# A change to a kernel

A Trainium2 kernel in Tile. Each change is traced through the code before it is run; then its result is given, and at the end why.

## The inputs

From the reference program:

~~~python
D_MODEL = 1024
BATCH = 1
SEQ = 256
DEPTH = 2
PLE_DIM = 256
EPS = 1e-6
CHUNK = 64
ROPE_THETA = 10000.0
RET_HEADS = 4
RET_DK = 128
RET_DV = 256
RET_QK = RET_HEADS * RET_DK
RET_V = RET_HEADS * RET_DV
GDN_HEADS = 8
GDN_DK = 128
GDN_DV = 128
GDN_QK = GDN_HEADS * GDN_DK
GDN_V = GDN_HEADS * GDN_DV
GDN_CONV_DIM = 2 * GDN_QK + GDN_V
CONV_WIDTH = 4
D_FF = 2816
N_EXPERTS = 8
TOP_K = 2
D_FF_EXPERT = 1408
N_DENSE = (DEPTH + 1) // 2
N_MOE = DEPTH // 2
OFF_RQ = RET_QK
OFF_RK = OFF_RQ + RET_QK
OFF_RV = OFF_RK + RET_V
OFF_RG = OFF_RV + RET_V
OFF_GQKV = OFF_RG + GDN_CONV_DIM
OFF_GZ = OFF_GQKV + GDN_V
OFF_GA = OFF_GZ + GDN_HEADS
OFF_GB = OFF_GA + GDN_HEADS
OFF_MG_RET = OFF_GB + D_MODEL
D_IN = OFF_MG_RET + D_MODEL
SPLIT_IDX = (OFF_RQ, OFF_RK, OFF_RV, OFF_RG, OFF_GQKV, OFF_GZ, OFF_GA, OFF_GB, OFF_MG_RET)
D_FF_2 = 4 * D_MODEL
NEG_BIG = -1e30
M_HEADS = 4
M_DIM = D_MODEL // 16
M_WIDTH = M_HEADS * M_DIM
M_CONV = 4
M_CHUNK = 128
A_HEADS = 4
Q_BLOCK = 128
def setup_inputs(seed=0):
    out = dict(first_inputs(seed))
    for name, value in second_inputs(seed + 1).items():
        if name != "x":
            out[name + "_2"] = value
    return out
def setup_inputs(seed=0):
    import zlib
    import numpy as np
    out = dict(_drawn_inputs(seed))
    spreads = {}
    factors = {'norm_ple': 8.0,
     'mlstm_norm_g_2': 8.0,
     'diff_q_norm_g_2': 5.569,
     'diff_k_norm_g_2': 5.584,
     'diff_subln_g_2': 4.465,
     'hgrn_lb_param_2': 2.857,
     'hgrn_norm_g_2': 8.0,
     'norm2_g_2': 2.724}
    for name, (base, spread) in spreads.items():
        noise = np.random.default_rng([zlib.crc32(name.encode()), seed]).standard_normal(out[name].shape)
        drawn = base * np.exp(spread * noise) if base else spread * noise
        out[name] = __import__('jax').numpy.asarray(drawn.astype(out[name].dtype))
    for name, factor in factors.items():
        out[name] = (out[name] * factor).astype(out[name].dtype)
    return out
~~~

## The kernel

This version passes the check below. Parts that the changes do not touch are left out, as marked.

~~~python
import math
from contextlib import ExitStack
import numpy as np
import concourse.bass as bass
import concourse.tile as tile
from concourse import mybir
from concourse._compat import with_exitstack
F32 = mybir.dt.float32
F32R = mybir.dt.float32r
I32 = mybir.dt.int32
BF16 = mybir.dt.bfloat16
AF = mybir.ActivationFunctionType
OP = mybir.AluOpType
AX = mybir.AxisListType
PSUM = bass.MemoryType.PSUM
DRAM = bass.MemoryType.DRAM
D = 1024
T = 256
EPS = 1e-6
def _cols(lo, hi, w=256):
    return [(0, 8, c, w) for c in range(lo, hi, w)]
def _plan():
# ... lines 23 to 39 left out
PLAN = _plan()
def _pack(w, pieces):
    out = []
    for k0, nk, c0, n in pieces:
        b = w[k0 * 128:(k0 + nk) * 128, c0:c0 + n].reshape(nk, 128, n).transpose(1, 0, 2)
        out.append(np.ascontiguousarray(b).reshape(-1))
    return np.concatenate(out)
def _offsets(pieces):
    off, o = {}, 0
    for k0, nk, c0, n in pieces:
        off[k0, c0] = (o, nk, n)
        o += nk * n * 128
    return off
def _consts():
# ... lines 54 to 83 left out
    c["slots"] = np.tile(np.arange(128), (128, 1))
    c["first"] = np.tile(8 - np.arange(8), (128, 1))
# ... lines 86 to 91 left out
CONSTS = _consts()
GROUPS = {
# ... lines 94 to 99 left out
FIRST = ("V0 gt c0 c1 c2 c3 q0 u R0 R1 r0 k0 V1 r1 q1 v0 L q2 q3 v1 v2 m0 "
# ... lines 101 to 103 left out
SECOND = ("hqf aq mvo ak av s s s a s s s a a s a mqk m a m m m hig m s m s a hout m",
          "hqf mvo ak s aq s s av a s s a a s s a a mqk m m m s hig s m m m a hout m")
ROWS = ([f"{n}.{l}" for l in range(2) for n in ("norm_mix", "ret_gn", "norm_ffn", "norm_ple")] + ["norm_final"]
        + [f"{n}.{l}" for l in range(2) for n in ("norm1_g_2", "norm2_g_2")])
class Split:
    def __init__(self, hi, lo):
        self.hi, self.lo = hi, lo
class Tiles:
    def __init__(self, t):
        self.t = t
# ... lines 114 to 126 left out
class Kernel:
    def __init__(self, ctx, tc, A, out):
        self.ctx, self.tc, self.nc, self.A, self.out = ctx, tc, tc.nc, A, out
        p = lambda name, **k: ctx.enter_context(tc.tile_pool(name=name, **k))
# ... lines 131 to 133 left out
        self.wp.tile([128, 16], F32, name="shift", bufs=1)
# ... lines 135 to 137 left out
        self.nm = p("nm", bufs=2)
# ... lines 139 to 147 left out
        self.h = [self.hp.tile([128, D], F32, name=f"h{t}") for t in range(2)]
# ... lines 149 to 154 left out
        self.one1 = self.cst.tile([128, 1], F32, name="one1")
        nc.vector.memset(self.one1, 1.0)
        self.ones = self.cst.tile([128, 128], F32, name="ones")
        nc.vector.memset(self.ones, 1.0)
        self.idb, self.negb, self.nidb = (self.cst.tile([128, 128], BF16, name=n) for n in ("idb", "negb", "nidb"))
# ... lines 160 to 162 left out
    def consts(self, group, pool, queue=None):
        names = GROUPS[group]
        ct = pool.tile([128, sum(CONSTS[k].shape[1] for k in names)], F32, name="c_" + group, bufs=1)
        (queue or self.nc.gpsimd).dma_start(ct, self.A["c_" + group])
        o = 0
        for k in names:
            w = CONSTS[k].shape[1]
            self.c[k] = ct[:, o:o + w]
            o += w
    def piece(self, w, k0, c0, pool=None):
        name = w.split(".")[0]
        if name not in self.off:
            self.off[name] = _offsets(PLAN[name])
        o, nk, n = self.off[name][k0, c0]
        src = self.A[w]
        m = nk * n
        nc = self.nc
        raw = self.ahead.pop((w, k0, c0), None)
        if raw is None:
            if pool is not None:
                raw = pool.tile([128, m], F32, name=f"ahead{c0}")
            elif self.raw is None or self.turn == 0:
                raw = self.wp.tile([128, 2080], F32, name="wraw", bufs=2)
            else:
                raw = self.raw.tile([128, 2048], F32, name="xraw")
            self.turn ^= 1
            nc.sync.dma_start(raw[:, :m], bass.AP(tensor=src.tensor, offset=src.offset + o, ap=[[m, 128], [1, m]]))
        if pool is not None:
            self.ahead[w, k0, c0] = raw
            return
        hs, ls = [], []
        half = max(nk // 2, 1)
        for i in range(nk // half):
            hi = self.wp.tile([128, 1088], F32R, name="whi", bufs=4)
            lo = self.wp.tile([128, 1088], F32R, name="wlo", bufs=4)
            s = slice(i * half * n, (i + 1) * half * n)
            mm = half * n
            nc.scalar.activation(hi[:, :mm], raw[:, s], AF.Copy)
            nc.vector.tensor_tensor(lo[:, :mm], raw[:, s], hi[:, :mm], OP.subtract)
            h3 = hi[:, :mm].rearrange("p (k n) -> p k n", k=half)
            l3 = lo[:, :mm].rearrange("p (k n) -> p k n", k=half)
            for j in range(half):
                hs.append(h3[:, j, :])
                ls.append(l3[:, j, :])
        return hs, ls
    def bank(self, tag="acc", bufs=None):
        return self.ps.tile([128, 512], F32, name=tag, tag=tag, bufs=bufs or 4)
    def gemm_tok(self, x, wt, o, tok, k0=0, start=True, stop=True, passes=(0, 1, 2)):
        nc = self.nc
        hs, ls = wt
        n = len(hs)
        ts = slice(tok * 128, (tok + 1) * 128)
        for j in range(n):
            for i in passes:
                a, b = ((x.hi, hs), (x.lo, hs), (x.hi, ls))[i]
                nc.tensor.matmul(o, a[:, k0 + j, ts], b[j], start=start and i == 0 and j == 0,
                                 stop=stop and i == 2 and j == n - 1)
    def gemm_b(self, x, w, c0, cb, width=256, n=2, tt=False):
        ps = [self.bank("acc") for _ in range(2)]
# ... lines 222 to 236 left out
    def gemm_a(self, x, wt, ps, first=False):
        hs, ls = wt
        N = len(hs)
# ... lines 240 to 249 left out
    def new_split(self):
        hi = self.up.tile([128, 8 * T + 64], F32R, name="uhi")
        lo = self.up.tile([128, 8 * T + 64], F32R, name="ulo")
        return Split(Tiles(hi), Tiles(lo))
    def tsplit(self, src, x, t, nk=8, k0=0, scale=None):
        nc = self.nc
        for b in range(0, nk, 4):
            m = min(4, nk - b)
            ps = self.bank("sm")
            for j in range(m):
                nc.tensor.transpose(ps[:, j * 128:(j + 1) * 128], src[:, (b + j) * 128:(b + j + 1) * 128], self.ident)
            p3 = ps[:, :m * 128].rearrange("p (k n) -> p k n", k=m)
            if k0 + b == 4 and m == 4 and isinstance(x.hi, Tiles):
                p3 = ps[:, :512].rearrange("p (a k n) -> p a k n", a=2, k=2)
            ks, ts = slice(k0 + b, k0 + b + m), slice(t * 128, (t + 1) * 128)
            if scale is None:
                nc.scalar.activation(x.hi[:, ks, ts], p3, AF.Copy)
                nc.vector.tensor_tensor(x.lo[:, ks, ts], p3, x.hi[:, ks, ts], OP.subtract)
            else:
                nc.scalar.activation(x.hi[:, ks, ts], p3, AF.Copy, scale=scale)
                for d in range(2) if len(p3.shape) == 4 else (slice(None),):
                    i = (slice(None), d)
                    nc.vector.scalar_tensor_tensor(x.lo[:, ks, ts][i], p3[i], scale, x.hi[:, ks, ts][i], op0=OP.mult,
                                                   op1=OP.subtract)
    def t4(self):
        return self.nm.tile([128, D], F32, name="t4")
    def load_row(self, name, queue):
        src = self.A[name]
        self.rows[name] = self.nm.tile([128, D], F32, name="row")
        queue.dma_start(self.rows[name], bass.AP(tensor=src.tensor, offset=src.offset, ap=[[0, 128], [1, D]]))
    def row(self, name, queue=None):
        for n in ROWS[ROWS.index(name):][:2]:
            if n not in self.rows:
                self.load_row(n, queue or self.nc.gpsimd)
        return self.rows[name]
    def rsqrt(self, x, n, scale=1.0, eps=EPS, name="rq"):
        nc = self.nc
        tl = lambda i: self.sm.tile([128, n], F32, name=f"{name}{i}_{n}", bufs=4 if n == 1 else 2)
# ... lines 288 to 301 left out
    def mean_sq(self, x, sq=None):
        nc = self.nc
        if sq is None:
            sq = self.t4()
        ss = [self.sm.tile([128, 1], F32, name=f"ss{i}") for i in range(2)]
        for i in range(2):
            cs = slice(i * 512, (i + 1) * 512)
            nc.scalar.activation(sq[:, cs], x[:, cs], AF.Square, scale=1.0 / 32.0, accum_out=ss[i])
        nc.vector.tensor_tensor(ss[0], ss[0], ss[1], OP.add)
        return ss[0]
    def rms(self, t, g, out=None):
        nc = self.nc
        rs = self.rsqrt(self.mean_sq(self.h[t]), 1)
        xn = self.t4() if out is None else out
        for i in range(2):
            cs = slice(i * 512, (i + 1) * 512)
            nc.vector.scalar_tensor_tensor(xn[:, cs], self.h[t][:, cs], rs, g[:, cs], op0=OP.mult, op1=OP.mult)
        return xn
    def norm_t(self, g):
        u = self.new_split()
        for t in range(2):
            self.tsplit(self.rms(t, g), u, t)
        return u
    def norm_later(self, g, rs, xs=None, sq=(None, None), mid=None):
        nc = self.nc
        u = self.new_split()
        for t in range(2):
            x = self.t4()
            if xs is not None:
                xs.append(x)
            for i in range(2):
                cs = slice(i * 512, (i + 1) * 512)
                nc.vector.tensor_tensor(x[:, cs], self.h[t][:, cs], g[:, cs], OP.mult)
                self.tsplit(x[:, cs], u, t, nk=4, k0=4 * i)
            if mid and t == 0:
                mid()
        for t in range(2):
            rs.append(self.rsqrt(self.mean_sq(self.h[t], sq[t]), 1))
        return u
    def along_tokens(self, rs, dg=None, rsT=None):
        nc = self.nc
        if rsT is None:
            rsT = self.mp.tile([128, T], F32, name="rsT", bufs=1)
        if dg is None:
            dg = self.mp.tile([128, T], F32, name="dg", bufs=1)
# ... lines 347 to 353 left out
    def norm_twice(self, g0, g1, rs):
        nc = self.nc
        u = self.new_split()
        for t in range(2):
# ... lines 358 to 369 left out
            rs.append(self.sm.tile([128, 1], F32, name="r01", bufs=2))
            nc.vector.tensor_tensor(rs[t], r0, r1, OP.mult)
        return u
    def mixer(self, l):
        nc, tc = self.nc, self.tc
        with ExitStack() as cx:
            p = lambda name, **k: cx.enter_context(tc.tile_pool(name=name, **k))
            self.mp = p(f"mix{l}", bufs=2)
            self.n2 = 4
            self._mixer(l)
    def t2(self, name):
        return self.mp.tile([128, 512], F32, name=name, tag="t2", bufs=self.n2)
    def _mixer(self, l):
        nc, mp, c = self.nc, self.mp, self.c
        W = f"w_in.{l}"
        one = lambda shape, name, tag=None: mp.tile(shape, F32, name=name, tag=tag or name, bufs=1)
# ... lines 386 to 396 left out
        def loads(q):
            for i, n in enumerate(("a_log", "dt_bias")):
                s = self.A[f"{n}.{l}"]
                q.dma_start(gr[:, i * 8:(i + 1) * 8], bass.AP(tensor=s.tensor, offset=s.offset, ap=[[0, 128], [1, 8]]))
            q.dma_start(convw, self.A[f"conv_w.{l}"])
            s = self.A[f"gdn_gn.{l}"]
            q.dma_start(gdngn, bass.AP(tensor=s.tensor, offset=s.offset, ap=[[1, 128], [1, 1]]))
            self.consts("mixer", mp, q)
        def factors():
            for t in range(2):
                nc.vector.tensor_scalar(rh[t], rs[t], 0.5, None, op0=OP.mult)
                for n in ("cos", "sin"):
                    cs = c[n][:, t * 128:(t + 1) * 128]
                    nc.vector.tensor_scalar(cs, cs, rs[t], None, op0=OP.mult)
            st["rsT"] = self.along_tokens(rs, self.t2("dg"), self.t4()[:, 0:T])
# ... lines 412 to 416 left out
        def gates():
            def cb(t, ps):
                nc.vector.tensor_scalar(gx[:, t, :], ps[:, :8], rs[t], None, op0=OP.mult)
                nc.scalar.activation(beta[:, t * 8:(t + 1) * 8], ps[:, 8:16], AF.Tanh, scale=rh[t])
                nc.scalar.activation(m1[:, t, :242], ps[:, 16:258], AF.Tanh, scale=rh[t])
            self.gemm_b(u, W, 7168, cb, 258, 1)
            st["G"] = self.gates(gx, beta, gr, [g4(f"em{t}", f"e{t}") for t in range(2)])
        hT = {nm: [g4(f"{nm}{t}", f"{nm}{t}") for t in range(2)] for nm in "kqv"}
        qss = one([128, 16], "qss")
        def conv(nm, i):
            G = st["G"]
# ... lines 428 to 492 left out
        def ret_v(i):
            def cb(t, ps):
                nc.scalar.activation(rv[:, t, i * 512:(i + 1) * 512], ps, AF.Copy, scale=rs[t])
            self.gemm_b(u, W, 1024 + i * 512, cb, tt=i == 0 and l == 1)
        def ret(h):
            pS = self.bank("sm")
            nc.tensor.matmul(pS[:, 0:256], rT["k"][:, h, 0:128], rT["q"][:, h, :], start=True, stop=True)
            nc.tensor.matmul(pS[:, 256:384], rT["k"][:, h, 128:256], rT["q"][:, h, 128:256], start=True, stop=True)
            S = self.t2("S")
# ... lines 502 to 510 left out
            for t in range(2):
                bs = self.sm.tile([128, 6], F32, name="bst")
# ... lines 513 to 523 left out
        def ret_gate(i):
            if i == 0:
                st["yr"], st["rgn"] = self.new_split(), self.row(f"ret_gn.{l}")
            def cb(t, ps):
                cs = slice(i * 512, (i + 1) * 512)
                g = self.t2("g")
                nc.scalar.activation(g, ps, AF.Silu, scale=rs[t])
                nc.vector.tensor_tensor(g, g, st["rgn"][:, cs], OP.mult)
                nc.vector.tensor_tensor(ry[:, t, cs], ry[:, t, cs], g, OP.mult)
                self.tsplit(ry[:, t, cs], st["yr"], t, nk=4, k0=4 * i)
            self.gemm_b(u, W, 2048 + i * 512, cb)
        def merge(i):
            if "mg" not in st:
                st["mg"] = t8("mg", "xa")
            a, w = 242 + 258 * i, 258
            b = a + w
            def cb(t, ps):
                if a < 1024:
                    e = min(b, 1024)
                    nc.scalar.activation(m1[:, t, a:e], ps[:, :e - a], AF.Tanh, scale=rh[t])
                if b > 1024:
                    s = max(a, 1024)
                    nc.scalar.activation(st["mg"][:, t, s - 1024:b - 1024], ps[:, s - a:w], AF.Tanh, scale=rh[t])
            self.gemm_b(u, W, 7168 + 16 + a, cb, 258, 1)
        def br_ret(i):
            def cb(t, ps):
                cs = slice(i * 512, (i + 1) * 512)
                nc.vector.scalar_tensor_tensor(m1[:, t, cs], m1[:, t, cs], 1.0, ps, op0=OP.add, op1=OP.mult)
            self.gemm_b(st["yr"], f"w_br_ret.{l}", i * 512, cb)
        def gdn_gate(i):
            if i == 0:
                st["gz"] = t8("gz", "xb")
            def cb(t, ps):
                nc.scalar.activation(st["gz"][:, t, i * 512:(i + 1) * 512], ps, AF.Silu, scale=rs[t])
            self.gemm_b(u, W, 6144 + i * 512, cb)
        def gdn(step):
            if "go" not in st:
                st["go"] = self.gdn_out(st["G"], hT, g4)
            return next(st["go"], None)
        def gated(t):
            if t == 0:
                st["yg"] = self.new_split()
            o = st["G"]["o"][t]
            nc.vector.tensor_tensor(o, o, st["gz"][:, t, :], OP.mult)
            self.tsplit(o, st["yg"], t, scale=gdngn)
        steps = dict(gt=gates, u=lambda: self.gdn_u(st["G"], hT["k"], g4), L=lambda: self.gdn_lanes(st["G"]),
                     k0=lambda: self.gdn_k0(st["G"], hT["k"], g4), lv=lambda: self.gdn_levels(st["G"]))
        for name, f in dict(k=lambda i: conv("k", i), q=lambda i: conv("q", i), v=lambda i: conv("v", i),
                            R=lambda i: rope("qk"[i]), V=ret_v, r=ret, g=ret_gate, m=merge, b=br_ret, z=gdn_gate,
# ... lines 573 to 575 left out
        for i, step in enumerate(FIRST[l].split()):
            steps[step]()
            if i == 0 and l == 0:
                loads(nc.sync)
                self.row("norm_mix.0", nc.sync)
            if i == 0 and l == 1:
                factors()
        xm = self.new_split()
# ... lines 584 to 586 left out
            def cb(t, ps, i=i):
                cs = slice(i * 512, (i + 1) * 512)
                nc.vector.scalar_tensor_tensor(m[t][:, cs], mg[:, t, cs], 1.0, ps, op0=OP.add, op1=OP.mult)
                nc.vector.tensor_tensor(m[t][:, cs], m[t][:, cs], m1[:, t, cs], OP.add)
                self.tsplit(m[t][:, cs], xm, t, nk=4, k0=4 * i, scale=0.5)
            self.gemm_b(st["yg"], f"w_br_gdn.{l}", i * 512, cb)
        for i in range(2):
            def cb(t, ps, i=i):
                cs = slice(i * 512, (i + 1) * 512)
                nc.vector.tensor_tensor(self.h[t][:, cs], self.h[t][:, cs], ps, OP.add)
            self.gemm_b(xm, f"w_out.{l}", i * 512, cb, tt=i == 1)
    def gemm_down(self, x, w, k, acc, start, stop, k0=0):
        self.down_tok(x, self.piece(w, k, 0), acc, (0, 1), start, stop, k0)
    def down_tok(self, x, wt, acc, ts, start, stop, k0=0):
        hs, ls = wt
        width = 512 if isinstance(x.hi, Tiles) else 256
        for t in ts:
            for n in range(0, 1024, width):
                a, b = n % 512, n % 512 + width
                self.gemm_tok(x, ([q[:, n:n + width] for q in hs], [q[:, n:n + width] for q in ls]),
                              acc[t][n // 512][:, a:b], t, k0=k0, start=start and not a, stop=stop and b == 512)
    def last_downs(self, w, parts, acc, scale=None):
        wts = [self.piece(w, k, 0) for _, k, _ in parts]
        for t in range(2):
            for i, (x, _, k0) in enumerate(parts):
                self.down_tok(x, wts[i], acc, (t,), False, i == 1, k0)
            for n in range(2):
                ns = slice(n * 512, (n + 1) * 512)
                h = self.h[t][:, ns]
                if scale is None:
                    self.nc.vector.tensor_tensor(h, h, acc[t][n], OP.add)
                else:
                    self.nc.vector.scalar_tensor_tensor(h, acc[t][n], scale[t], h, op0=OP.mult, op1=OP.add)
    def ple_table(self, l, pt=None):
        nc = self.nc
        if pt is None:
            pt = self.pp.tile([128, 2, T], F32, name="pT", bufs=1)
        nc.gpsimd.dma_start(pt, self.A[f"p.{l}"])
        hi = self.pp.tile([128, 2, T], F32R, name="pThi", bufs=1)
        lo = self.pp.tile([128, 2, T], F32R, name="pTlo", bufs=1)
# ... lines 627 to 629 left out
        ple = self.pp.tile([128, 2, D], F32, name="ple", bufs=1)
        hs, ls = self.piece(f"w_ple.{l}", 0, 0)
        def part(t, n):
            ns = slice(n * 512, (n + 1) * 512)
            ps = self.bank("sm")
            self.gemm_tok(x, ([a[:, ns] for a in hs], [a[:, ns] for a in ls]), ps, t)
            nc.scalar.activation(ple[:, t, ns], ps, AF.Copy)
        return ple, [lambda t=t, n=n: part(t, n) for t in range(2) for n in range(2)]
    def ple(self, l, ple):
# ... lines 639 to 641 left out
        half = self.sm.tile([128, 2], F32, name="half", bufs=1)
# ... lines 643 to 645 left out
            def cb(t, ps, i=i):
                cs = slice(i * 512, (i + 1) * 512)
                g = self.t2("pg")
                nc.scalar.activation(g, ps, AF.Tanh, scale=half[:, t:t + 1])
                nc.vector.scalar_tensor_tensor(g, g, 1.0, ple[:, t, cs], op0=OP.add, op1=OP.mult)
                nc.vector.scalar_tensor_tensor(self.h[t][:, cs], g, 0.5, self.h[t][:, cs], op0=OP.mult, op1=OP.add)
            self.gemm_b(u, f"w_ple_gate.{l}", i * 512, cb, tt=True)
    def ffn(self):
        nc = self.nc
        with self.tc.tile_pool(name="pl0", bufs=1) as self.pp, self.tc.tile_pool(name="ffn", bufs=2) as self.mp:
            rs = []
            ple, parts = self.ple_table(0)
            u = self.norm_later(self.row("norm_ffn.0"), rs, mid=lambda: (parts[0](), parts[1]()))
            for f in parts[2:]:
                f()
# ... lines 661 to 663 left out
            for i in range(11):
                ps = []
                for w in ("ffn_w_gate", "ffn_w_up"):
                    wt = self.piece(w, 0, i * 256)
                    ps.append(self.bank("sm"))
                    self.gemm_a(u, wt, ps[-1], i == 0 and len(ps) == 1)
                    if down:
                        down()
# ... lines 672 to 677 left out
                hi = self.mp.tile([128, 2, T], F32R, name="hhi", bufs=3)
                lo = self.mp.tile([128, 2, T], F32R, name="hlo", bufs=3)
# ... lines 680 to 689 left out
        yield
    def final_norm(self):
        with self.tc.tile_pool(name="fin", bufs=2) as self.mp:
            g = self.row("norm_final")
            for t in range(2):
                self.rms(t, g, self.h[t])
    def moe(self):
        nc = self.nc
        with self.tc.tile_pool(name="pl1", bufs=1) as self.pp:
            with self.tc.tile_pool(name="moe", bufs=2) as self.mp, self.tc.tile_pool(name="xraw", bufs=2) as self.raw:
                self._moe()
            self.raw = None
            yield
            with self.tc.tile_pool(name="plg", bufs=2) as self.mp:
                self.ple(1, self.ple1)
        yield
    def _moe(self):
        nc, mp, c = self.nc, self.mp, self.c
        one = lambda shape, name, dt=F32: mp.tile(shape, dt, name=name, bufs=1)
        self.consts("moe", mp)
        rt = one([128, 8, 8], "router")
        nc.gpsimd.dma_start(rt, self.A["router"])
        rhi, rlo = one([128, 8, 8], "rhi", F32R), one([128, 8, 8], "rlo", F32R)
        nc.vector.tensor_copy(rhi, rt)
        nc.vector.tensor_tensor(rlo, rt, rhi, OP.subtract)
        rs, xn = [], []
        uk = [(one([128, D], f"ukh{t}", F32R), one([128, D], f"ukl{t}", F32R)) for t in range(2)]
        self.ple1, parts = self.ple_table(
            1, mp.tile([128, 1408], F32, name="pT", tag="hh", bufs=1)[:, 0:2 * T].rearrange("p (k n) -> p k n", k=2))
        parts[0]()
        u = self.norm_later(self.row("norm_ffn.1"), rs, xn, [lo for _, lo in uk])
        for f in parts[1:3]:
            f()
        lg, lT = one([128, 2, 8], "lg"), mp.tile([128, 1408], F32, name="lT", tag="hh", bufs=1)[0:8, 0:T]
        pl, pt = self.bank("acc"), self.bank("sm")
        for t in range(2):
            ts = slice(t * 128, (t + 1) * 128)
            n = 0
            for a, b in ((u.hi, rhi), (u.hi, rlo), (u.lo, rhi)):
                for j in range(8):
                    nc.tensor.matmul(pl[0:8, ts], b[:, j, :], a[:, j, ts], start=n == 0, stop=n == 23)
                    n += 1
        nc.vector.tensor_copy(lT, pl[0:8, :T])
        for t in range(2):
            nc.tensor.transpose(pt[:, t * 8:(t + 1) * 8], lT[:, t * 128:(t + 1) * 128], self.ident[0:8, 0:8])
            nc.vector.tensor_scalar(lg[:, t, :], pt[:, t * 8:(t + 1) * 8], rs[t], None, op0=OP.mult)
        for t in range(2):
            hi, lo = uk[t]
            nc.scalar.activation(hi, xn[t], AF.Copy)
            nc.vector.tensor_tensor(lo, xn[t], hi, OP.subtract)
        first = c["first"][:, None, :].to_broadcast([128, 2, 8])
        mx, oh = [one([128, 2], f"mx{i}") for i in range(2)], [one([128, 2, 8], f"oh{i}") for i in range(2)]
        w, wm = one([128, 2, 8], "w"), one([128, 2], "wm")
        bc = lambda x: x[:, :, None].to_broadcast([128, 2, 8])
        for i in range(2):
            nc.vector.tensor_reduce(mx[i], lg, axis=AX.X, op=OP.max)
            nc.vector.tensor_tensor(w, lg, bc(mx[i]), OP.is_equal)
            nc.vector.tensor_tensor(w, w, first, OP.mult)
            nc.vector.tensor_reduce(wm, w, axis=AX.X, op=OP.max)
            nc.vector.tensor_tensor(oh[i], w, bc(wm), OP.is_equal)
            if i == 0:
                nc.vector.scalar_tensor_tensor(lg, oh[0], -3e38, lg, op0=OP.mult, op1=OP.add)
        sel = one([128, 2, 8], "sel")
        nc.vector.tensor_tensor(sel, oh[0], oh[1], OP.add)
        pp = self.bank("sm")
        nc.tensor.matmul(pp[:, 0:16], c["tri"], sel.rearrange("p t e -> p (t e)"), start=True, stop=True)
        nc.tensor.matmul(pp[:, 16:32], self.ones, sel.rearrange("p t e -> p (t e)"), start=True, stop=True)
        parts[3]()
        e, gw = one([128, 2], "e"), one([128, 2, 8], "gw")
        nc.vector.tensor_tensor(e, mx[1], mx[0], OP.subtract)
        nc.scalar.activation(e, e, AF.Exp)
        r = one([128, 2], "r")
        nc.vector.tensor_scalar(r, e, 1.0, None, op0=OP.add)
        nc.vector.reciprocal(r, r)
        nc.vector.tensor_tensor(e, e, r, OP.mult)
        nc.vector.tensor_tensor(gw, oh[0], bc(r), OP.mult)
        nc.vector.tensor_tensor(w, oh[1], bc(e), OP.mult)
        nc.vector.tensor_tensor(gw, gw, w, OP.add)
        rhl = one([128, 2, 2], "rhl", F32R)
        for t in range(2):
            nc.vector.tensor_copy(rhl[:, t, 0:1], rs[t])
            nc.vector.tensor_tensor(rhl[:, t, 1:2], rs[t], rhl[:, t, 0:1], OP.subtract)
        ghl = one([128, 2, 8, 2], "ghl", F32R)
        nc.vector.tensor_copy(ghl[:, :, :, 0], gw)
        nc.vector.tensor_tensor(ghl[:, :, :, 1], gw, ghl[:, :, :, 0], OP.subtract)
        pos, cnt = one([128, 2, 8], "pos"), one([128, 8], "cnt")
        tot = one([128, 2, 8], "tot")
        nc.vector.tensor_copy(tot, pp[:, 16:32].rearrange("p (t e) -> p t e", t=2))
        nc.vector.tensor_copy(pos, pp[:, 0:16].rearrange("p (t e) -> p t e", t=2))
        nc.vector.tensor_tensor(pos[:, 1, :], pos[:, 1, :], tot[:, 0, :], OP.add)
        nc.vector.tensor_tensor(cnt, tot[:, 0, :], tot[:, 1, :], OP.add)
        nc.vector.tensor_tensor(pos, pos, sel, OP.mult)
        self.experts(uk, pos, ghl, rhl, 0)
        most, mosti = one([128, 1], "most"), one([128, 1], "mosti", I32)
        nc.vector.tensor_reduce(most, cnt, axis=AX.X, op=OP.max)
        nc.vector.tensor_copy(mosti, most)
        self.piece("w_ple_gate.1", 0, 0, self.pp)
        n = nc.values_load(mosti[0:1, 0:1], min_val=0, max_val=256)
        with self.tc.If(n > 128):
            self.experts(uk, pos, ghl, rhl, 1)
    def experts(self, uk, pos, ghl, rhl, s):
        nc, mp, c = self.nc, self.mp, self.c
        ps1 = mp.tile([128, 16], F32, name="ps1", bufs=1)
        nc.vector.tensor_scalar(ps1, pos.rearrange("p t e -> p (t e)"), -1.0 - 128 * s, None, op0=OP.add)
        x = self.gather(uk, pos, ghl, rhl, ps1, 0)
        scatter = None
        for e0 in range(0, 8, 2):
            xe, gs, PT = x
            out = []
            for e in range(2):
                hh = mp.tile([128, 1408], F32, name="hh", tag="hh", bufs=1)
                for i in range(4):
                    if i == 2 and e == 0 and scatter:
                        scatter()
                    ps = []
                    for w in ("exp_w_gate", "exp_w_up"):
                        ps.append(self.bank("acc"))
                        for k in (0, 4):
                            wt = self.piece(f"{w}.{e0 + e}", k, i * 352)
                            self.gemm_tok(xe, wt, ps[-1][:, :352], e, k0=k, start=k == 0, stop=k == 4)
                    cs = slice(i * 352, (i + 1) * 352)
                    nc.scalar.activation(hh[:, cs], ps[0][:, :352], AF.Silu, scale=gs[e][:, 1:2])
                    nc.vector.scalar_tensor_tensor(hh[:, cs], ps[1][:, :352], gs[e][:, 1:2], hh[:, cs], op0=OP.mult, op1=OP.mult)
                hT = Split(mp.tile([128, 11, 128], F32R, name="hThi", bufs=1), mp.tile([128, 11, 128], F32R, name="hTlo", bufs=1))
                self.tsplit(hh, hT, 0, nk=11)
                if e == 0 and e0 < 6:
                    x = self.gather(uk, pos, ghl, rhl, ps1, e0 + 2)
                py = [self.bank("acc") for _ in range(2)]
                for k in range(0, 11, 2):
                    hs, ls = self.piece(f"exp_w_down.{e0 + e}", k, 0)
                    for n in range(2):
                        ns = slice(n * 512, (n + 1) * 512)
                        self.gemm_tok(hT, ([a[:, ns] for a in hs], [a[:, ns] for a in ls]), py[n], 0, k0=k, start=k == 0,
                                      stop=k == 10)
                y = Split(mp.tile([128, D], F32R, name="yhi"), mp.tile([128, D], F32R, name="ylo"))
                for n in range(2):
                    ns = slice(n * 512, (n + 1) * 512)
                    nc.scalar.activation(y.hi[:, ns], py[n], AF.Copy, scale=gs[e][:, 0:1])
                    nc.vector.scalar_tensor_tensor(y.lo[:, ns], py[n], gs[e][:, 0:1], y.hi[:, ns], op0=OP.mult,
                                                   op1=OP.subtract)
                out.append(y)
            def scatter(PT=PT, out=out):
                for t in range(2):
                    for n in range(2):
                        ns = slice(n * 512, (n + 1) * 512)
                        po = self.bank("sm")
                        i = 0
                        for e in range(2):
                            for y in (out[e].hi, out[e].lo):
                                nc.tensor.matmul(po, PT[:, e, t * 128:(t + 1) * 128], y[:, ns], start=i == 0, stop=i == 3)
                                i += 1
                        nc.vector.tensor_tensor(self.h[t][:, ns], self.h[t][:, ns], po, OP.add)
        scatter()
    def gather(self, uk, pos, ghl, rhl, ps1, e0):
        nc, mp, c = self.nc, self.mp, self.c
        P, PT = [], mp.tile([128, 2, T], F32R, name="PT")
        for t in range(2):
            p = mp.tile([128, 2, 128], F32R, name=f"P{t}", bufs=1)
            for e in range(2):
                nc.vector.tensor_scalar(p[:, e, :], c["slots"], ps1[:, t * 8 + e0 + e:t * 8 + e0 + e + 1], None,
                                        op0=OP.is_equal)
            P.append(p)
        pt = self.bank("sm")
        for e in range(2):
            for t in range(2):
                nc.tensor.transpose(pt[:, (e * 2 + t) * 128:(e * 2 + t + 1) * 128], P[t][:, e, :].bitcast(F32), self.ident)
        nc.scalar.activation(PT, pt.rearrange("p (e n) -> p e n", e=2), AF.Copy)
        xe = self.new_split()
        for i, dst in ((0, xe.hi), (1, xe.lo)):
            for k in range(0, 8, 2):
                pg = self.bank("sm")
                for j in range(2):
                    ks = slice((k + j) * 128, (k + j + 1) * 128)
                    for t in range(2):
                        nc.tensor.matmul(pg[:, j * 256:(j + 1) * 256], uk[t][i][:, ks], P[t], start=t == 0, stop=t == 1)
                nc.scalar.activation(dst[:, k:k + 2, :], pg.rearrange("p (k n) -> p k n", k=2), AF.Copy)
        gs = []
        for e in range(2):
            pg = self.bank("sm")
            for t in range(2):
                nc.tensor.matmul(pg[:, 0:2], P[t][:, e, :], ghl[:, t, e0 + e, :], start=t == 0, stop=t == 1)
            for t in range(2):
                nc.tensor.matmul(pg[:, 2:4], P[t][:, e, :], rhl[:, t, :], start=t == 0, stop=t == 1)
            g2 = self.sm.tile([128, 2], F32, name="gs")
            g3 = self.sm.tile([128, 2, 2], F32, name="g3")
            nc.vector.tensor_copy(g3, pg[:, 0:4].rearrange("p (a b) -> p a b", a=2))
            nc.vector.tensor_tensor(g2, g3[:, :, 0], g3[:, :, 1], OP.add)
            gs.append(g2)
        return xe, gs, PT
    def log1p_exp_neg_abs(self, x, shape):
        nc = self.nc
        n = shape[1]
        s = [self.sm.tile(shape, F32, name=f"sp{i}_{n}", bufs=1) for i in range(3)]
        z, u, e = s
        nc.vector.scalar_tensor_tensor(z, x, -1.0, x, op0=OP.mult, op1=OP.max)
        nc.scalar.activation(z, z, AF.Exp, scale=-1.0)
        nc.vector.tensor_scalar(u, z, 1.0, None, op0=OP.add)
        nc.vector.scalar_tensor_tensor(e, u, -1.0, z, op0=OP.add, op1=OP.subtract)
        nc.scalar.activation(z, u, AF.Ln)
        nc.vector.reciprocal(u, u)
        nc.vector.tensor_tensor(e, e, u, OP.mult)
        nc.vector.tensor_tensor(z, z, e, OP.subtract)
        return z
    def gates(self, gx, beta, gr, em):
        nc, mp = self.nc, self.mp
        self.tc.keep_in_program_order(nc.scalar.preload_act_table_set("natural_log_exp_and_others"))
        ga = mp.tile([128, 16], F32, name="ga", bufs=1)
        g3 = ga.rearrange("p (t h) -> p t h", t=2)
        nc.vector.tensor_tensor(g3, gx, gr[:, None, 8:16].to_broadcast([128, 2, 8]), OP.add)
        sp = self.log1p_exp_neg_abs(ga, [128, 16])
        nc.vector.scalar_tensor_tensor(sp, ga, 0.0, sp, op0=OP.max, op1=OP.add)
        ea = mp.tile([128, 8], F32, name="ea", bufs=1)
        nc.scalar.activation(ea, gr[:, 0:8], AF.Exp)
        s3 = sp.rearrange("p (t h) -> p t h", t=2)
        nc.vector.scalar_tensor_tensor(g3, s3, -1.0, ea[:, None, :].to_broadcast([128, 2, 8]), op0=OP.mult, op1=OP.mult)
        nc.vector.tensor_scalar(beta, beta, 0.5, 0.5, op0=OP.mult, op1=OP.add)
        pg = self.bank("sm")
        nc.tensor.matmul(pg[:, 0:16], self.c["tri"], ga, start=True, stop=True)
        nc.tensor.matmul(pg[:, 16:32], self.ones, ga, start=True, stop=True)
        gc = mp.tile([128, 32], F32, name="gc", bufs=1)
        nc.vector.tensor_copy(gc, pg[:, :32])
        dl = mp.tile([128, 16], F32, name="dl", bufs=1)
        nc.vector.tensor_tensor(dl, gc[:, 16:32], gc[:, 0:16], OP.subtract)
        nc.scalar.activation(dl, dl, AF.Exp)
        eg = mp.tile([128, 16], F32, name="eg", bufs=1)
        nc.scalar.activation(eg, gc[:, 0:16], AF.Exp)
        ngc = mp.tile([128, 16], F32, name="ngc", bufs=1)
        nc.vector.tensor_scalar(ngc, gc[:, 0:16], -1.0, None, op0=OP.mult)
        for t in range(2):
            for b in range(2):
                pr = self.bank("sm")
                for j in range(4):
                    h = b * 4 + j
                    js = slice(j * 128, (j + 1) * 128)
                    nc.tensor.matmul(pr[:, js], ga[:, t * 8 + h:t * 8 + h + 1].to_broadcast([128, 128]), self.c["tri"],
                                     start=True, stop=False)
                    nc.tensor.matmul(pr[:, js], self.negb, self.idb, start=False, stop=True)
                for j in range(4):
                    h = b * 4 + j
                    nc.scalar.activation(em[t][:, h * 128:(h + 1) * 128], pr[:, j * 128:(j + 1) * 128], AF.Exp,
                                         bias=ngc[:, t * 8 + h:t * 8 + h + 1])
        return dict(em=em, beta=beta, dl=dl, eg=eg)
    def gdn_u(self, G, kT, g4):
        nc, mp = self.nc, self.mp
        U = mp.tile([128, 16, 128], F32, name="U", bufs=1)
        G["U"] = U
        kk = mp.tile([128, 16], F32, name="kk", bufs=1)
# ... lines 937 to 953 left out
        col = lambda n: mp.tile([128, 16], F32, name=n, bufs=1)
# ... lines 955 to 967 left out
        scr = self.dr.tile([16, 4, 32, 32], F32, name="scrU", bufs=2)
# ... lines 969 to 971 left out
        L = self.t4()
# ... lines 973 to 975 left out
    def gdn_k0(self, G, kT, g4):
        nc = self.nc
        k0 = g4("k0tok", "ra")
        G["k0"] = k0
        for b in range(2):
            pt = self.bank("sm")
            for j in range(4):
                h = b * 4 + j
                nc.tensor.transpose(pt[:, j * 128:(j + 1) * 128], kT[0][:, h * 128:(h + 1) * 128], self.ident)
            nc.vector.tensor_tensor(k0[:, b * 512:(b + 1) * 512].rearrange("p (h d) -> p h d", h=4),
                                    pt.rearrange("p (h d) -> p h d", h=4),
                                    G["dl"][:, b * 4:(b + 1) * 4, None].to_broadcast([128, 4, 128]), OP.mult)
    def gdn_lanes(self, G):
        nc, mp = self.nc, self.mp
        U, L = G["U"], G["L"]
# ... lines 991 to 1000 left out
        scr = self.dr.tile([16, 4, 32, 2, 16], F32, name="scrX", bufs=2)
# ... lines 1002 to 1004 left out
    def gdn_levels(self, G):
        nc, mp = self.nc, self.mp
        U, scr = G["U"], G["scr"]
        XA = mp.tile([128, 16, 64], F32, name="XA", bufs=1)
        nc.vector.memset(XA[0:32, :, 32:64], 0.0)
        Xc = mp.tile([128, 16, 32], F32, name="Xc", bufs=1)
# ... lines 1011 to 1048 left out
    def gdn_out(self, G, hT, g4):
# ... lines 1050 to 1065 left out
        R = v[0]
        S = qs = None
        for t in range(2):
# ... lines 1069 to 1089 left out
            if t == 0:
                S = g4("S", "rb")
                for b in range(2):
# ... lines 1093 to 1096 left out
                    nc.scalar.activation(S[:, bs(b)], pS, AF.Copy)
            o = g4(f"o{t}", ("q0", "e0")[t])
            sq = self.t4()
            for b in range(2):
# ... lines 1101 to 1110 left out
            ss = self.sm.tile([128, 8], F32, name="oss")
# ... lines 1112 to 1120 left out
    def sig_log(self, x, n, sg=None):
        nc = self.nc
        L = self.t2("L")[:, :n]
        if sg is None:
            sg = self.t2("sg")[:, :n]
        nc.scalar.activation(sg, x, AF.Exp, scale=-1.0)
        nc.scalar.activation(L, sg, AF.Ln, bias=self.one1)
        nc.scalar.activation(sg, L, AF.Exp, scale=-1.0)
        return L, sg
    def colx(self, name, n, k=1, o=0):
        src = self.A[name]
        r = self.mp.tile([128, 1], F32, name="q_" + name.split(".")[0], bufs=1)
        for i in range(k):
            self.nc.gpsimd.dma_start(r[i * n:(i + 1) * n, :], bass.AP(tensor=src.tensor, offset=src.offset + o, ap=[[1, n], [1, 1]]))
        return r
    def rowx(self, name, n, o=0):
        src = self.A[name]
        r = self.mp.tile([128, n], F32, name="r_" + name.split(".")[0], bufs=1)
        self.nc.gpsimd.dma_start(r, bass.AP(tensor=src.tensor, offset=src.offset + o, ap=[[0, 128], [1, n]]))
        return r
    def second(self, l):
        self.n2 = 5
        with self.tc.tile_pool(name=f"sec{l}", bufs=2) as self.mp:
            self._second(l)
    def _second(self, l):
        nc, mp, c = self.nc, self.mp, self.c
        W = f"w_in_2.{l}"
        self.consts("second", mp)
        one = lambda shape, name, dt=F32: mp.tile(shape, dt, name=name, bufs=1)
# ... lines 1150 to 1167 left out
        for nm in "qk":
# ... lines 1169 to 1235 left out
        def g_a(nm, c0):
            aT[nm] = one([128, 4, T], "a" + nm)
            def cb(t, ps, nm=nm):
# ... lines 1239 to 1241 left out
                ss = self.sm.tile([128, 8], F32, name="ass")
# ... lines 1243 to 1253 left out
                a, b = (mp.tile([128, 8, 16], F32, name=n, bufs=2) for n in ("ropa", "ropb"))
# ... lines 1255 to 1265 left out
        def g_av():
            def cb(t, ps):
                nc.scalar.activation(av[:, t, :], ps, AF.Copy, scale=rs[t])
            self.gemm_b(u, W, 2056, cb)
# ... lines 1270 to 1290 left out
        def g_hig():
            def cb(t, ps):
                nc.scalar.activation(hv[:, t, :], ps[:, 0:256], AF.Copy, scale=rs[t])
                x = self.t2("hx")[:, 0:256]
                nc.vector.tensor_scalar(x, ps[:, 256:512], rs[t], -85.0, op0=OP.mult, op1=OP.max)
                _, sg = self.sig_log(x, 256)
                nc.vector.tensor_tensor(hg[:, t, :], x, sg, OP.mult)
            self.gemm_b(u, W, 3080, cb)
        def c_hout():
# ... lines 1300 to 1309 left out
            ss = self.sm.tile([128, 8], F32, name="hss")
# ... lines 1311 to 1319 left out
        for step in SECOND[l].split():
            if step in gen:
                next(gen[step], None)
            elif step == "mvo":
                g_mvo()
                G = self.mlstm_gates(mg, gb, negb, nidb, one)
# ... lines 1326 to 1365 left out
    def hgrn_scores(self, hT, S2):
        nc, c = self.nc, self.c
        q3, k3, B3 = hT[:, 0], hT[:, 1], hT[:, 2]
        E = self.t2("E")
# ... lines 1370 to 1385 left out
        for i, b in enumerate((64, 32, 16, 8, 4, 2, 1, 0)):
            if b:
                E = self.t2("E")
                v = lambda x: x.rearrange("p (g s i) -> p g s i", s=2, i=b)
                G = 256 // b
# ... lines 1391 to 1460 left out
    def mlstm_out(self, G, mT, mv, mo, mng, mix, xm, one):
# ... lines 1462 to 1465 left out
        for h in range(4):
            pa, ct = h % 2, h // 2
            if not pa:
                two = [self.bank("sm") for _ in range(2)]
                for o, x, y in ((slice(0, 256), slice(0, 128), slice(0, 256)), (slice(256, 384), slice(128, 256), slice(128, 256))):
# ... lines 1471 to 1494 left out
        ss = self.sm.tile([128, 8], F32, name="mss")
# ... lines 1496 to 1507 left out
    def attention(self, aT, av, ars, idb, negb, nlam, sub, mix, xm, one):
# ... lines 1509 to 1511 left out
        for h in range(4):
            hs = slice(h * 128, (h + 1) * 128)
            p = self.mp.tile([128, 2, 384], F32, name="pp")
            a = self.mp.tile([128, 384], F32, name="aa")
            mx = self.sm.tile([128, 2, 3], F32, name="amx")
            nb = self.sm.tile([128, 2, 2], F32, name="anb")
            w = self.sm.tile([128, 2, 2], F32, name="aw")
# ... lines 1519 to 1542 left out
            def tail(h=h, hs=hs, a=a):
                pt = self.bank("sm")
                for j in range(3):
                    nc.tensor.transpose(pt[:, j * 128:(j + 1) * 128], a[:, j * 128:(j + 1) * 128], self.ident)
                at = self.mp.tile([128, 384], F32, name="at")
                nc.scalar.activation(at, pt[:, 0:384], AF.Copy)
                po = self.bank("sm")
                nc.tensor.matmul(po[:, 0:128], at[:, 0:128], av[:, 0, hs], start=True, stop=True)
                nc.tensor.matmul(po[:, 128:256], at[:, 128:256], av[:, 0, hs], start=True, stop=False)
                nc.tensor.matmul(po[:, 128:256], at[:, 256:384], av[:, 1, hs], start=False, stop=True)
                for t in range(2):
                    nc.scalar.activation(mix[t][:, 256 + h * 128:256 + (h + 1) * 128], po[:, t * 128:(t + 1) * 128], AF.Copy)
# ... lines 1555 to 1557 left out
        for t in range(2):
# ... lines 1559 to 1562 left out
            ss = self.sm.tile([128, 4], F32, name="ass4")
# ... lines 1564 to 1572 left out
    def ffn2(self, l):
        nc = self.nc
        with self.tc.tile_pool(name=f"ff2{l}", bufs=2) as self.mp:
            rs = []
            u = self.norm_later(self.row(f"norm2_g_2.{l}"), rs)
            rs2 = [self.sm.tile([128, 1], F32, name="rs2", bufs=2) for _ in range(2)]
# ... lines 1579 to 1582 left out
            for i in range(16):
# ... lines 1584 to 1592 left out
                hi = self.mp.tile([128, 2, T], F32R, name="hhi", bufs=3)
                lo = self.mp.tile([128, 2, T], F32R, name="hlo", bufs=3)
# ... lines 1595 to 1602 left out
    def finish(self):
        for t in range(2):
            for n, q in ((0, self.nc.sync), (512, self.nc.scalar)):
                q.dma_start(self.out[t * 128:(t + 1) * 128, n:n + 512], self.h[t][:, n:n + 512])
# ... lines 1607 to 1610 left out
            def first(l=l, g=g):
                g["it"] = self.moe() if l else self.ffn()
                gens.append(g["it"])
                next(g["it"])
# ... lines 1615 to 1627 left out
def tile_two_blocks(ctx: ExitStack, tc: tile.TileContext, A, out, stop=None, start=None):
    Kernel(ctx, tc, A, out).run(stop, start)
# ... lines 1630 to 1658 left out
_OUT = ((T, D), "float32")
def kernel(**inputs):
# ... lines 1661 to 1664 left out
    for name, a in layout(inputs).items():
        n = "in_" + name.replace(".", "_")
        arrays[n] = a
        A[name] = nc.dram_tensor(n, a.shape, mybir.dt.from_np(a.dtype), kind="ExternalInput").ap()
    out = nc.dram_tensor("out_0", _OUT[0], mybir.dt.from_np(np.dtype(_OUT[1])), kind="ExternalOutput").ap()
    with tile.TileContext(nc, schedule_with_timeline_sim=True) as tc:
        tile_two_blocks(tc, A, out)
    r = run_bass_kernel_spmd(nc, [arrays], core_ids=[0])
    return r.results[0]["out_0"].reshape(1, T, D)
~~~

## The check

Each version is built for the chip and then run in the instruction-level simulator with its race detector on. The run must end, and the outputs must be finite and agree with the reference within bounds. A version can fail by a data race, a semaphore race, a deadlock, NaN or inf, wrong values, a read of memory that it has not written, or a refusal by the build. The simulator fills memory that was never written with NaN and refuses most reads of bytes that still belong to an earlier tile. Tile gives a tile its slot at its first write; tiles of one tag take their slots in the order in which the code first writes them, while other ready work may be reordered; a deadlock over slots is found when the kernel is built. The race detector takes semaphore waits and drains, with what follows from them, as order. Queue order serves between TensorE's matmuls and transposes, except in the row-tile case below; on another engine it does not order a compute instruction's write after an earlier compute instruction's read, whatever the distance. It also counts as data races, when nothing orders them, two engines on one PSUM bank and 32-partition quadrant, reads included; two matmuls from different row tiles of one tiling mode into one bank and quadrant; and two Pool instructions in which different Q7 cores both read or both write the same 16 partitions, the cores being counted from each operand's start partition. A wait on an engine's compute instruction covers its earlier compute instructions. Most reads of SBUF or PSUM bytes last written under another tensor's name are refused, padding included.

## Change 1, to the kernel above

~~~diff
--- before.py
+++ after.py
@@ -779,15 +779,16 @@
         nc.vector.tensor_tensor(pos[:, 1, :], pos[:, 1, :], tot[:, 0, :], OP.add)
         nc.vector.tensor_tensor(cnt, tot[:, 0, :], tot[:, 1, :], OP.add)
         nc.vector.tensor_tensor(pos, pos, sel, OP.mult)
-        self.experts(uk, pos, ghl, rhl, 0)
         most, mosti = one([128, 1], "most"), one([128, 1], "mosti", I32)
         nc.vector.tensor_reduce(most, cnt, axis=AX.X, op=OP.max)
         nc.vector.tensor_copy(mosti, most)
+        def rest():
+            n = nc.values_load(mosti[0:1, 0:1], min_val=0, max_val=256)
+            with self.tc.If(n > 128):
+                self.experts(uk, pos, ghl, rhl, 1)
+        self.experts(uk, pos, ghl, rhl, 0, rest)
         self.piece("w_ple_gate.1", 0, 0, self.pp)
-        n = nc.values_load(mosti[0:1, 0:1], min_val=0, max_val=256)
-        with self.tc.If(n > 128):
-            self.experts(uk, pos, ghl, rhl, 1)
-    def experts(self, uk, pos, ghl, rhl, s):
+    def experts(self, uk, pos, ghl, rhl, s, mid=None):
         nc, mp, c = self.nc, self.mp, self.c
         ps1 = mp.tile([128, 16], F32, name="ps1", bufs=1)
         nc.vector.tensor_scalar(ps1, pos.rearrange("p t e -> p (t e)"), -1.0 - 128 * s, None, op0=OP.add)
@@ -812,7 +813,7 @@
                     nc.vector.scalar_tensor_tensor(hh[:, cs], ps[1][:, :352], gs[e][:, 1:2], hh[:, cs], op0=OP.mult, op1=OP.mult)
                 hT = Split(mp.tile([128, 11, 128], F32R, name="hThi", bufs=1), mp.tile([128, 11, 128], F32R, name="hTlo", bufs=1))
                 self.tsplit(hh, hT, 0, nk=11)
-                if e == 0 and e0 < 6:
+                if e == 0 and e0 < 6 and not (mid and e0 == 2):
                     x = self.gather(uk, pos, ghl, rhl, ps1, e0 + 2)
                 py = [self.bank("acc") for _ in range(2)]
                 for k in range(0, 11, 2):
@@ -839,6 +840,11 @@
                                 nc.tensor.matmul(po, PT[:, e, t * 128:(t + 1) * 128], y[:, ns], start=i == 0, stop=i == 3)
                                 i += 1
                         nc.vector.tensor_tensor(self.h[t][:, ns], self.h[t][:, ns], po, OP.add)
+            if mid and e0 == 2:
+                scatter()
+                scatter = None
+                mid()
+                x = self.gather(uk, pos, ghl, rhl, ps1, e0 + 2)
         scatter()
     def gather(self, uk, pos, ghl, rhl, ps1, e0):
         nc, mp, c = self.nc, self.mp, self.c
~~~

### Trace

1. The diff, hunk by hunk.
   - `_moe`: `most`, `mosti`, the `tensor_reduce` and the I32 copy move ahead of the experts. `values_load` and the `If` move into a closure `rest`, passed as `mid` to `self.experts(uk, pos, ghl, rhl, 0, rest)`. The prefetch `self.piece("w_ple_gate.1", ...)` now follows everything.
   - `experts` signature: new argument `mid=None`; the nested call passes none.
   - Gather guard: `not (mid and e0 == 2)` skips the early gather for expert pair 4 in the outer call.
   - End of the `e0 == 2` trip: `scatter()`, `scatter = None`, `mid()`, then `x = self.gather(uk, pos, ghl, rhl, ps1, e0 + 2)`. Tags touched: `ps1`, `P0`, `P1`, `PT`, `gs`, `g3`, `hh`, `hThi`, `hTlo`, `yhi`, `ylo`, `uhi`, `ulo`, the weight tags and the banks `acc` and `sm`.

2. The moved reduction. `cnt` is written by `nc.vector.tensor_tensor(cnt, tot[:, 0, :], tot[:, 1, :], OP.add)` two lines above. `most` is [128,1] and reads `cnt`; `mosti` reads `most`. All are VectorE on SBUF, and each byte is written under its own name before its read. `tot[:, 0, :]` and `tot[:, 1, :]` are the `self.ones` matmul's sums over partitions, so partition 0 holds full counts, which `mosti[0:1, 0:1]` needs. `most` and `mosti` are `bufs=1` tiles with one allocation each, as before. Closed by the `cnt` line.

3. Python control flow in `experts`, outer call, s = 0.
   - Before the loop: `x` = gather for pair 0.
   - e0 = 0: `scatter` is None; at e = 0 the guard is `0 < 6 and not (mid and False)`, so pair 2 is gathered. `scatter` then binds pair 0's `PT` and `out`.
   - e0 = 2: at e = 0, i = 2 pair 0 is scattered. The guard is false, so nothing is gathered. At the end `scatter` binds pair 2, runs at once and becomes None. `mid()` runs; then pair 4 is gathered.
   - e0 = 4: `xe, gs, PT = x` unpacks pair 4; `scatter` is None, so i = 2 skips; pair 6 is gathered at e = 0.
   - e0 = 6: pair 4 is scattered at i = 2; the final `scatter()` handles pair 6.
   
   Each of the pairs 0, 2, 4, 6 is gathered once and scattered once. Does `scatter = None` clash with the inner `def scatter`? Both are one local of `experts`, and the nested call has its own frame. Values would be right arithmetically: `self.h[t]` receives the same additions in another order.

4. Which outer tiles are still alive across `mid()`? Walking the tags at that moment:
   - `PT` for pair 2: its last reader is the scatter just run. Dead.
   - `yhi`, `ylo` of pair 2: read by the same scatter. Dead.
   - `xe` and `gs` of pair 2: last read in e = 1's GEMMs and the writes of `y.hi` and `y.lo`. Dead.
   - `hh`, `hThi`, `hTlo`: read by `tsplit` and the down GEMM of e = 1. Dead.
   - `P0`, `P1` of pair 2: read within its gather. Dead.
   - `ps1`: allocated once at the head of the outer call and read by every gather. The gathers for pairs 4 and 6 still lie ahead. Alive.
   - `uk`, `pos`, `ghl`, `rhl`: `one(...)` tiles, allocated once in `_moe` and only read by the nested call, so no second tile competes for their slots.

5. So `ps1` is the suspicion: what does the nested call do with that tag? Inside the `If`, `self.experts(uk, pos, ghl, rhl, 1)` begins with `ps1 = mp.tile([128, 16], F32, name="ps1", bufs=1)` and writes it with `nc.vector.tensor_scalar(ps1, pos.rearrange(...), -1.0 - 128 * s, None, op0=OP.add)`, s = 1. It is the same pool `mp` (`self.mp`, the "moe" pool), the same name and hence the same tag, with one slot of 128 × 64 bytes. A second tile of that tag gets its slot at its first write, and only after the first tile is released.

6. When is the outer `ps1` released? After all its accessors. These include the `nc.vector.tensor_scalar(p[:, e, :], c["slots"], ps1[:, t * 8 + e0 + e: ...], None, op0=OP.is_equal)` lines: 4 per gather (2 t × 2 e), 16 for the outer call. By the point of `mid()`, 8 of them are written (pairs 0 and 2). The remaining 8, for pairs 4 and 6, stand in the code after the `If`. The nested write of `ps1` therefore depends on those 8.

7. Could the scheduler simply hoist the pair 4 and pair 6 gathers ahead of the `If`, since other ready work may be reordered? Each such read writes `p`, a tile `P{t}` with `bufs=1`. The nested call has four gathers of its own, each first-writing `P0` and `P1`. In code order the first writes of tag `P0` run: outer 0, outer 2, nested 0, 2, 4, 6, outer 4, outer 6. Tiles of one tag are first written in that order, so outer 4's `P0` needs the nested gathers' `P0` tiles to have been written and released. The nested `P0` writes take as scalar operand the nested `ps1`, which must be written first.

8. The cycle, in full: nested `ps1` write → needs the release of outer `ps1` → needs the outer pair 4 gather's `is_equal` reads → need the `P0` slot in turn → needs the nested gathers' `P0` → need the nested `ps1` write. Separately, the `If` is a discrete scheduling unit, so its interior cannot be interleaved with the outer gather that follows. Both routes give the same stop. The count at run time does not matter: the instructions of the `If` are traced and need slots whether or not n > 128.

9. Was this cycle open before the change? There the `If` followed the whole outer call, so all 16 outer reads of `ps1` preceded the nested write, and the slot came free. The new order is what leaves 8 reads behind.

10. Remaining places. Could the read of the outer `ps1` instead return the nested tile's bytes? That would need the slot to be handed over while an accessor is outstanding, and release depends on all accessors, so it is not reached. The prefetch for `w_ple_gate.1` uses the pool `self.pp` under its own name `ahead0`, with no tie to `ps1`. New operands: none with a new engine or memory kind; `values_load` still reads `mosti` from SBUF. Space: no new tag and no larger tile. `up`, `sm` and `ps` buffer counts are partly in left-out lines (`__init__`), but no outer tile from them stays live across `mid()` by step 4.

11. Weighing. Data flow, indices and values close. The single-slot tag `ps1` has its old tile read after its new tile's first write in code order, and the single-slot `P0` and `P1` tags keep those reads from moving forward. That is a wait cycle on every schedule, met while slots are assigned at build, before any simulation. The forecast is a deadlock over slots.

Verdict before the run: it deadlocks (chance of passing: 4 in 100).

### Result

The version deadlocked.

~~~text
DeadlockException: Deadlock detected!
Tile row_20476 (needed by I-20477, InstDMACopy from kernel.py::279) is waiting for a slot of tag 'row' (without tag= or offset=, a tile's tag is its name) of pool 'nm' (bufs=2); all of that tag's slots are held by row_10724, row_20138.
Tile ps1_13247 (needed by I-13246, BassTileConditionalBlock from kernel.py::787) is waiting for a slot of tag 'ps1' (without tag= or offset=, a tile's tag is its name) of pool 'moe' (bufs=1); all of that tag's slots are held by ps1_10936.
If the tiles on a line above must be live at the same time, raise bufs= for their tag or give some of them another tag.
  line 1676, in kernel: with tile.TileContext(nc, schedule_with_timeline_sim=True) as tc:
~~~

## Trying a fix

Steps 5 to 8 found this fault: ps1_13247, wanted by the conditional block, waits for ps1_10936 in the one slot of pool 'moe'. The repair must end the outer tile's reads before `mid()`; refilling `ps1` afterwards does so without added space. The row line is likely the queue behind it.

~~~diff
--- before.py
+++ after.py
@@ -845,4 +845,6 @@
                 scatter = None
                 mid()
+                ps1 = mp.tile([128, 16], F32, name="ps1", bufs=1)
+                nc.vector.tensor_scalar(ps1, pos.rearrange("p t e -> p (t e)"), -1.0 - 128 * s, None, op0=OP.add)
                 x = self.gather(uk, pos, ghl, rhl, ps1, e0 + 2)
         scatter()
~~~

The first `ps1` is now last read by the gather for pair 2, before the block, and the third one is written after the nested readers, with `s` still 0 and `pos` unchanged. Tag order and code order then agree for `ps1`, `P0` and `P1`, and no space is added. The remaining risk is a slot or ordering fault around a conditional block in mid-call that the first deadlock hid, perhaps in left-out pool counts. Chance of passing: 86 in 100.

The patched version passed the check.

The pass confirms that the slot cycle was the fault and that nothing hidden behind it fails the check; the patched version was not run on a chip. The patch cures the fault and keeps the nested call in mid-call. It adds one VectorE write, and the gathers for pairs 4 and 6 now wait for that refill. Giving the nested tile a tag of its own should also serve, at the price of a second small slot. The outer reads could then stay behind `mid()`, so the word "must" in the plan of the patch was too strict. That the `row` line was only a queue behind the fault was marked likely, and the pass agrees.

## Why change 1 failed

The deciding rule is that tiles of one tag share its `bufs` slots and that a slot comes free only after all accessors of its tile. The sharing is printed in the message, and the order of first writes in the rules of the check. Before the change the `If` stood after the whole outer call, so every outer read of the single-slot tile came before the nested write. In the patched version the refill after `mid()` restores that: no tile of the tag is read after the next one's first write in code order.

On a chip. The build stops while the instructions are being ordered, so no program exists and nothing reaches a chip.

The trace in hindsight. The forecast was right, by the real cause. Steps 5 and 6 decided it: one slot for the tag, and 8 of the 16 outer reads still behind the `If`. Step 7 rightly shut the hoisting escape through `P0`. Step 8 is wrong to call the `If` as a discrete unit a second route to the stop: that alone does not keep a whole gather from moving ahead of the `If`, and it is the tag order of step 7 that does. Step 4's list of live tiles is borne out: the patched version deals with `ps1` alone, so no other tile held across `mid()` blocks the build. Step 10 rested partly on left-out buffer counts in `__init__`; the pass settles that doubt. The trace did not foresee the `row` line, which the result shows beside the `ps1` one.

To carry over. When a call is moved into the middle of another call of the same function, list each tile of that function and its helpers that the outer call still reads afterwards and whose tag the nested call fills too. If these tiles, together with those of the tag that the nested call must hold at once, outnumber the tag's `bufs`, and the later reads cannot move ahead of the nested call, the build deadlocks over slots.
